# A change to a kernel

A Trainium2 kernel in raw Bass. Each change is traced through the code before it is run; then its result is given, and at the end why.

## The inputs

From the reference program:

~~~python
D_MODEL = 1024
BATCH = 1
SEQ = 256
DEPTH = 2
MEM_LEN = 256
EPS = 1e-6
D_FF = 2816
CONV_WIDTH = 3
CONV_CH = D_MODEL // 2
SWA_HEADS = 8
SWA_KV_HEADS = 2
SWA_HEAD_DIM = 64
WINDOW = 128
MOBA_HEADS = 8
MOBA_KV_HEADS = 4
MOBA_HEAD_DIM = D_MODEL // MOBA_HEADS
MOBA_BLOCK = 256
MOBA_TOPK = 3
MOBA_Q_CHUNK = 16
REL_BUCKETS = 32
REL_MAX_DIST = 128
REL_HEADS = SWA_HEADS
XA_HEADS = 4
XA_HEAD_DIM = 128
XA_W = XA_HEADS * XA_HEAD_DIM
N_EVEN = (DEPTH + 1) // 2
N_ODD = DEPTH // 2
SWA_Q_W = SWA_HEADS * SWA_HEAD_DIM
SWA_KV_W = SWA_KV_HEADS * SWA_HEAD_DIM
EVEN_IN = 3 * CONV_CH + SWA_Q_W + 2 * SWA_KV_W
EVEN_MIX = CONV_CH + SWA_Q_W
MOBA_Q_W = MOBA_HEADS * MOBA_HEAD_DIM
MOBA_KV_W = MOBA_KV_HEADS * MOBA_HEAD_DIM
ODD_IN = MOBA_Q_W + 2 * MOBA_KV_W
DEPTH_2 = 1
CHUNK = 64
D_PLE = 256
D_CONV = 512
CONV_WIDTH_2 = 31
N_HEADS_GLA = 4
D_GLA_K = 256
D_GLA_V = 512
HEAD_K = D_GLA_K // N_HEADS_GLA
HEAD_V = D_GLA_V // N_HEADS_GLA
GATE_RANK = 16
GATE_TAU = 16.0
def setup_inputs(seed=0):
    out = dict(first_inputs(seed))
    for name, value in second_inputs(seed + 1).items():
        if name != "x":
            out[name + "_2"] = value
    return out
def setup_inputs(seed=0):
    import zlib
    import numpy as np
    out = dict(_drawn_inputs(seed))
    spreads = {}
    factors = {'ffn1_norm': 3.516,
     'ev_sinks': 4.247,
     'xa_norm': 8.0,
     'mem_norm': 8.0,
     'ffn2_norm': 5.214,
     'conv_b_2': 3.878,
     'conv_ln_g_2': 3.096,
     'conv_ln_b_2': 8.0,
     'gate_b_2': 3.905,
     'gla_norm_2': 3.432,
     'ffn2_norm_2': 3.567,
     'ple_norm_2': 7.155}
    for name, (base, spread) in spreads.items():
        noise = np.random.default_rng([zlib.crc32(name.encode()), seed]).standard_normal(out[name].shape)
        drawn = base * np.exp(spread * noise) if base else spread * noise
        out[name] = __import__('jax').numpy.asarray(drawn.astype(out[name].dtype))
    for name, factor in factors.items():
        out[name] = (out[name] * factor).astype(out[name].dtype)
    return out
~~~

## The kernel

This version passes the check below. Parts that the changes do not touch are left out, as marked.

~~~python
from contextlib import ExitStack
import numpy as np
import concourse.bass as bass
from concourse import mybir
P = 128
T = 256
NT = T // P
D = 1024
KD = D // P
FF = 2816
UC = 256
BLOCK = 512
NB = 6
LAST_FF = 5 * BLOCK
HALF = 1024
# ... lines 16 to 27 left out
RAW = 3
SPL = 6
# ... lines 30 to 36 left out
CONV_STRIPS = P // CONV_GROUP
# ... lines 38 to 49 left out
VECTORS, COL_OF, _at = [], {}, 0
# ... lines 51 to 57 left out
    COL_OF[_name] = _at
# ... lines 59 to 81 left out
def build(nc, a, out):
    units = []
# ... lines 84 to 107 left out
    def ffn(gate, up, down):
        ffns.append((len(units), gate, up, down))
        ffn_units(gate, up, down)
# ... lines 111 to 160 left out
    n_half = 2 * len(units)
    landed, in_slot = [], [0] * RAW
    for u, (kind, _) in enumerate(units):
        in_slot[u % RAW] += 32 if kind in (PAIRED, BOTH) else 16
        landed.append(in_slot[u % RAW])
    with ExitStack() as ctx:
        def sb(name, shape, dt=F32):
            return ctx.enter_context(nc.sbuf_tensor(name, shape, dt))
        raw = sb("raw", [P, RAW, 2 * HALF])
        w_hi = sb("w_hi", [P, SPL, HALF], F32R)
        w_lo = sb("w_lo", [P, SPL, HALF], F32R)
        x = sb("x", [P, NT, D])
        xT = sb("xT", [P, KD, 2, T], F32R)
        xT_hi, xT_lo = xT[:, :, 0, :], xT[:, :, 1, :]
# ... lines 175 to 193 left out
        table = sb("table", [8, 32])
        bank = ctx.enter_context(nc.psum_tensor("bank", [P, 8, 512], F32))
# ... lines 196 to 210 left out
        mem_in = arena[:, 8192:10240].rearrange("p (t d) -> p t d", t=NT)
# ... lines 212 to 256 left out
        groups_of_pair = 2 * CONV_STRIPS
        strips = [arena[:, at:at + groups_of_pair * STRIP].rearrange("p (g c) -> p g c", c=STRIP) for at in (7268, 2120)]
        def tap_weights(tile):
            m = (memT_lo if tile >= 2 else memT_hi)[:, :, :].rearrange("p k t -> p (k t)").bitcast(F32)
            return m[:, (tile % 2) * HALF:(tile % 2 + 1) * HALF].rearrange("p (j c) -> p j c", c=CONV_GROUP)
# ... lines 262 to 268 stand in the diff
            hi_ready lo_ready half_done
            residual mean_sq mem_rstd_ready mem_normed diag_ready scale_psum scale_ready scaled xT_psum xT_hi_ready xT_lo_ready acc_ready
            gate_done hidden_ready hid_T_ready hidden_hi_ready hidden_lo_ready late_rstd_ready
            q_ready proj_sb nat_sb vT_ready v_psum scores first_rows max_ready exp_ready probs_ready probT_psum probT_even probT_odd
            out_psum y_hi_ready y_lo_ready conv_v_ready conv_ready conv_tap dve_step act_step
            rank_psum decays gla_operands gla_scores score_ready kv_psum states_ready ln_ready
            k_nat_psum k_nat_ready glu_ready glu_stored first_strips_loaded second_strips_loaded conv_psum conv_evac o_square gated pair_summed mean_psum var_in var_psum gate_ready gate_added with_gain last_d first_guess pool_root ple_rstd_ready final_sq_ready final_rstd_ready act_result dve_result""".split()
        sem = {n: ctx.enter_context(nc.semaphore(n)) for n in names}
        raw_ready = [ctx.enter_context(nc.semaphore(f"raw_ready{i}")) for i in range(RAW)]
        block = ctx.enter_context(nc.Block())
        def d_bank(t, n):
# ... lines 280 to 286 left out
        def raw_half(v):
            kind = units[v // 2][0]
            slot = raw[:, (v // 2) % RAW, :]
            hi, lo = w_hi[:, v % SPL, :], w_lo[:, v % SPL, :]
            if kind in (ROWS, WIDE, BOTH):
                return slot[:, (v % 2) * HALF:(v % 2 + 1) * HALF], hi, lo
            if kind == COLS:
                src = slot.rearrange("p (k f) -> p k f", k=KD)[:, :, (v % 2) * P:(v % 2 + 1) * P]
                return src, *(m.rearrange("p (k f) -> p k f", k=KD) for m in (hi, lo))
            if kind == PAIRED:
                src = slot.rearrange("p (h k i d) -> p i k h d", k=KD, h=2, i=2)[:, v % 2]
# ... lines 298 to 305 stand in the diff
            return 8 + 12 * (b - 1) if b else 0
        out_rows = out[0].rearrange("(t p) d -> p t d", p=P)
        @block.sync
        def _(sp):
            def load_x(n):
                part = slice(n * UC, (n + 1) * UC)
                sp.dma_start(x[:, :, part], a["x"][0].rearrange("(t p) d -> p t d", p=P)[:, :, part])\
                    .then_inc(sem[f"x{n}_loaded"], 16)
            def load(u, src, i=None):
                slot = u % RAW
                if u >= RAW:
                    ready = 2 * (u - RAW) + 2
                    sp.wait_ge(sem["lo_ready"], ready if i is None else ready + LOOP_HALVES * i)
                kind = units[u][0]
                if kind == RANK:
                    dst = raw[:, slot, 0:HALF].rearrange("p (k f) -> p k f", k=KD)
                elif kind == PAIRED:
                    for h in range(2):
                        dst = raw[:, slot, h * HALF:(h + 1) * HALF].rearrange("p (k c) -> p k c", k=KD)
                        sp.dma_start(dst, src[:, :, h, :]).then_inc(raw_ready[slot], 16)
                    return
                elif kind == BOTH:
                    dst = raw[:, slot, :].rearrange("p (k w f) -> p w k f", k=4, w=2)
                    for n in range(2):
                        sp.dma_start(dst[:, n], src[n]).then_inc(raw_ready[slot], 16)
                    return
                elif kind == ROWS:
                    dst = raw[:, slot, :].rearrange("p (s n) -> p s n", s=2)
                elif kind == WIDE:
                    dst = raw[:, slot, :].rearrange("p (k f) -> p k f", k=4)
                else:
                    dst = raw[:, slot, :].rearrange("p (k f) -> p k f", k=KD)
                if u == 0:
                    sp.dma_start(col_rows[0:FIRST_ROWS, 0, :], rows_of_vector(a["ffn1_norm"]))\
# ... lines 340 to 350 stand in the diff
                    sp.dma_start(dst[:, 2:4, :], src[:, 2:4, :]).then_inc(raw_ready[slot], 16)
                    for n in range(2, 4):
                        load_x(n)
                    return
                sp.dma_start(dst, src).then_inc(raw_ready[slot], 16)
            u = 0
            done = 0
            while u < len(units):
                if done < len(ffns) and u == ffns[done][0]:
# ... lines 360 to 384 stand in the diff
                    load(u, units[u][1])
                    u += 1
            for n in range(2):
                sp.wait_ge(sem["act_result"], n + 1)
                part = slice(n * 512, (n + 1) * 512)
                sp.dma_start(out_rows[:, 0, part], result[:, 0, part]).then_inc(sem["out_stored"], 16)
            for n, part in enumerate((slice(512, 768), slice(768, D))):
                sp.wait_ge(sem["dve_result"], n + 1)
                sp.dma_start(out_rows[:, 1, part], result[:, 1, part]).then_inc(sem["out_stored"], 16)
            sp.wait_ge(sem["out_stored"], 16 * 6)
        @block.gpsimd
        def _(pool):
# ... lines 397 to 404 left out
            with nc.allow_non_contiguous_dma(reason="1024 values by channel"):
                pool.dma_start(cols[:, FIRST_ROWS:FIRST_COLS], a["mem_norm"].rearrange("(k p) -> p k", p=P))\
                    .then_inc(sem["mem_gain_loaded"], 16)
            pool.wait_ge(sem["table_loaded"], 16)
            starts = bucket_starts()
            for b in range(32):
                lo, hi = 256 - starts[b + 1], 256 - starts[b]
# ... lines 412 to 416 left out
            for name, n, at in VECTORS[2:]:
                if name != "conv_w_2":
                    pool.dma_start(col_rows[at % P:at % P + n, at // P, :], rows_of_vector(a[name]))\
                        .then_inc(sem["vectors_loaded"], 16)
            first_taps = COL_OF["first_taps"] - 2 * P
            pool.dma_start(col_rows[first_taps:first_taps + CONV_TAPS, 2, :], a["conv_w_2"][0, :, 0:P])\
                .then_inc(sem["vectors_loaded"], 16)
            pool.wait_ge(sem["rows_zero"], 1)
            for r in range(CONV_STRIPS):
                taps = a["conv_w_2"][0, r * CONV_STEPS:min((r + 1) * CONV_STEPS, CONV_TAPS), :]
                n = taps.shape[0] * (4 * P // CONV_GROUP)
                pool.dma_start(col_rows[0:n, 1, r * CONV_GROUP:(r + 1) * CONV_GROUP],
                               taps.rearrange("j (s c) -> (j s) c", c=CONV_GROUP)).then_inc(sem["vectors_loaded"], 16)
# ... lines 430 to 504 left out
        def _(act):
            c = Counter(act, sem)
            v_next = [0]
            def split(i=None, v=None):
                v = v_next[0] if v is None else v
                if v >= n_half:
                    return
                slot = (v // 2) % RAW
                if v % 2 == 0 or v == 1:
                    need = landed[v // 2]
                    act.wait_ge(raw_ready[slot], need if i is None else need + 16 * LOOP_HALVES // 2 // RAW * i)
                if v >= SPL:
                    need = v - SPL + 1
                    act.wait_ge(sem["half_done"], need if i is None else need + LOOP_HALVES * i)
                src, hi, _ = raw_half(v)
                act.activation(hi, src, ACT.Copy).then_inc(sem["hi_ready"], 1)
                if i is None:
                    v_next[0] += 1
# ... lines 523 to 533 left out
            def xT_his(gain, hi, by_bank=False, ks=range(KD)):
                for k in ks:
                    if by_bank:
                        if k % 2 == 0:
                            c.next("xT_psum")
                        src = bank[:, 2 + k % 4 // 2, (k % 2) * T:(k % 2 + 1) * T]
                    else:
                        c.next("xT_psum")
                        src = bank[:, k, 0:T]
                    last = act.activation(hi[:, k, :], src, ACT.Copy, scale=gain_of(gain, k))
                    if not by_bank or k % 2:
                        last.then_inc(sem["xT_hi_ready"], 1)
            def norm(gain):
                xT_his(gain, xT_hi, ks=range(4))
                c.next("residual", 3)
                mean_square(0)
                c.next("residual")
# ... lines 551 to 557 stand in the diff
                gate_at = 4 if b else 6
                def silu():
                    act.wait_ge(sem["half_done"], plus(f.v0 + first_half(b) + gate_at, LOOP_HALVES))
                    if f.b0 or b:
                        act.wait_ge(sem["hidden_ready"], plus(2 * (f.b0 + b), 2))
                    if f.late and b == 0:
                        act.wait_ge(sem["late_rstd_ready"], 1)
                    n = UC if b == NB - 1 else BLOCK
                    for t in range(NT):
                        act.activation(act_gate[:, t, 0:n], bank[:, t, 0:n], ACT.Silu, scale=rstd[:, t:t + 1])\
                            .then_inc(sem["gate_done"], 1)
                def hidden_high(tiles, src_tiles):
                    act.wait_ge(sem["hid_T_ready"], plus(f.b0 + b + (1 if b == NB - 1 and tiles.start else 0), 1))
                    act.activation(hid_hi[:, tiles, :], hid_T[:, src_tiles, :], ACT.Copy).then_inc(sem["hidden_hi_ready"], 1)
                if first is not None:
                    first()
                for n in range(n_splits):
# ... lines 575 to 580 stand in the diff
                        hidden_high(slice(4, 6), slice(0, 2))
                if after is not None:
                    after()
                if i is None:
                    v_next[0] = base + n_splits
            def memory_squares():
                act.wait_ge(sem["mem_loaded"], 16)
                for t in range(NT):
                    mean_square(t, mem_in, mem_sq)
            def memory_scale():
                c.next("mem_rstd_ready")
                for t in range(NT):
                    act.activation(mem_in[:, t, :], mem_in[:, t, :], ACT.Copy, scale=mem_rstd[:, t:t + 1])\
                        .then_inc(sem["mem_normed"], 1)
# ... lines 595 to 606 stand in the diff
                    ffn_block(f, 1, first=memory_squares)
                    def memory_part(part):
                        act.wait_ge(sem["mem_gain_loaded"], 16)
                        xT_his(COL_OF["mem"], memT_hi, by_bank=True, ks=range(4 * part, 4 * part + 4))
                    ffn_block(f, 2, first=memory_scale, after=lambda: memory_part(0))
                    ffn_block(f, 3, after=lambda: memory_part(1))
                    ffn_block(f, 4)
                else:
                    with act.Fori(0, NB - 3) as i:
                        ffn_block(f, 1, i)
                    ffn_block(f, NB - 2)
                ffn_block(f, NB - 1)
                assert v_next[0] == f.v0 + FFN_HALVES + LEAD - 1
            def evac(n, dst, b, func=ACT.Copy, src=None):
                act.wait_ge(sem["half_done"], n)
                src = bank[:, b, :] if src is None else src
                act.activation(dst, src, func).then_inc(sem["nat_sb"], 1)
            def evac_nat(n, dst, b, func=ACT.Copy):
# ... lines 625 to 638 left out
            def evac_q(n, b):
                act.wait_ge(sem["half_done"], n)
                act.activation(q_sb[:, 2 * b:2 * b + 2, :], halves(bank[:, b, :]), ACT.Copy).then_inc(sem["q_ready"], 1)
# ... lines 642 to 656 left out
            def probT_copies(groups, which):
                for g in range(len(groups)):
                    c.next("probT_psum")
                    if g % 2 == which:
                        act.activation(probT[:, g, :], bank[:, PROBT_BANK[g], :], ACT.Copy)\
                            .then_inc(sem["probT_even"], 1)
            def y_hi(n_banks, dst):
                for n in range(n_banks):
# ... lines 665 to 696 stand in the diff
            evac_q(v + 2, 0)
            splits(2)
            evac_q(v + 4, 1)
            splits(2)
            evac(v + 6, conv_c[:, 0, :], 6)
# ... lines 702 to 705 left out
            act.activation(swa_vT, bank[:, 5, 0:T], ACT.Copy).then_inc(sem["vT_ready"], 1)
            splits(1)
            c.next("v_psum")
            for t in range(NT):
                last = act.activation(swa_v[:, t, :], bank[:, 7, t * P:(t + 1) * P], ACT.Copy,
# ... lines 711 to 713 left out
            for _ in range(4):
# ... lines 715 to 729 left out
            for n in range(2):
                act.wait_ge(sem["conv_ready"], n + 1)
                act.activation(yT_hi[:, 2 * n:2 * n + 2, :], halves(conv_y[:, n, :]), ACT.Copy).then_inc(sem["y_hi_ready"], 1)
# ... lines 733 to 782 left out
            def second_squares():
# ... lines 784 to 786 left out
                act.dma_start(gain_row[:, :], a["final_norm_2"].rearrange("(a n) -> a n", a=1).to_broadcast([P, D]))\
                    .then_inc(sem["gain_loaded"], 16)
# ... lines 789 to 813 left out
            def strip_loads(pair, name):
                act.wait_ge(sem["glu_stored"], 16 * (pair + 1))
                first = 0 if pair else CONV_STRIPS
# ... lines 817 to 840 left out
            act.activation(k_nat, bank[:, 4, :], ACT.Copy).then_inc(sem["k_nat_ready"], 1)
# ... lines 842 to 865 left out
            for n in range(4):
# ... lines 867 to 872 left out
                act.activation(yT_hi[:, n, :], conv_acc[:, n, :], ACT.Copy).then_inc(sem["y_hi_ready"], 1)
# ... lines 874 to 882 left out
            def square(t, c0, c1, part):
                act.wait_ge(sem["gate_added"], part + 1)
                act.activation(squares[:, t, c0:c1], x[:, t, c0:c1], ACT.Square, scale=1.0 / 32,
                               accum_out=final_sq[:, part:part + 1]).then_inc(sem["final_sq_ready"], 1)
# ... lines 887 to 894 left out
            act.wait_ge(sem["half_done"], n_half)
# ... lines 896 to 910 left out
            for n, part in enumerate(parts):
                act.wait_ge(sem["act_result"], 3 + n)
                act.dma_start(out_rows[:, 1, part], result[:, 1, part]).then_inc(sem["out_stored"], 16)
        @block.vector
        def _(dve):
            c = Counter(dve, sem)
            v_next = [0]
# ... lines 918 to 920 left out
            def split(i=None, v=None):
                v = v_next[0] if v is None else v
                if v >= n_half:
                    return
                dve.wait_ge(sem["hi_ready"], v + 1 if i is None else v + 1 + LOOP_HALVES * i)
                src, hi, lo = raw_half(v)
                dve.tensor_tensor(lo, src, hi.bitcast(F32), ALU.subtract).then_inc(sem["lo_ready"], 1)
                if i is None:
                    v_next[0] += 1
# ... lines 930 to 944 left out
            def rstd_of_both(done="dve_step"):
                c.next("mean_sq", 2)
                rsqrt(rstd, mean_sq, small[:, 4:6], small[:, 6:8], done)
# ... lines 948 to 977 left out
            def first_norm():
                dve.wait_ge(sem["gain_loaded"], 16)
                for t in range(NT):
                    for n in range(2):
                        part = slice(n * 512, (n + 1) * 512)
# ... lines 983 to 987 left out
                link(dve.tensor_tensor(rstd, rstd, first_rstd, ALU.mult), "late_rstd_ready")
# ... lines 989 to 995 left out
            def residual_part(t, n, scale):
                part = x[:, t, n * 512:(n + 1) * 512]
# ... lines 998 to 1005 left out
            def hidden_product(f, b, i):
                n = UC if b == NB - 1 else BLOCK
                done = 8 if b and b < NB - 1 else (4 if b else 8)
                dve.wait_ge(sem["half_done"], f.v0 + first_half(b) + done if i is None
                            else f.v0 + first_half(b) + done + LOOP_HALVES * i)
                for t in range(NT):
                    ready = 2 * (f.b0 + b) + t + 1
                    dve.wait_ge(sem["gate_done"], ready if i is None else ready + 2 * i)
                    up = bank[:, t, UC:2 * UC] if b == NB - 1 else bank[:, 2 + t, :]
                    dve.scalar_tensor_tensor(hidden[:, t, 0:n], up, rstd[:, t:t + 1], act_gate[:, t, 0:n],
                                             ALU.mult, ALU.mult).then_inc(sem["hidden_ready"], 1)
                ready = 2 * (f.b0 + b) + 2
                dve.wait_ge(sem["hidden_ready"], ready if i is None else ready + 2 * i)
            def hidden_transposes(b, rows):
                g = 32
                n_tiles = 2 if b == NB - 1 else 4
# ... lines 1022 to 1026 left out
                                             by_block[q * g:(q + 1) * g, c_, :, 0:n_tiles, :])
                if rows[-1] == 3:
                    last.then_inc(sem["hid_T_ready"], 1)
            def hidden_low(f, b, i):
                ready = f.b0 + b + 1
                dve.wait_ge(sem["hidden_hi_ready"], ready if i is None else ready + i)
# ... lines 1033 to 1043 stand in the diff
                if late:
                    second_norm()
                if b:
                    hidden_low(f, b - 1, i)
                n = 1
                if b == NB - 1:
                    for n in range(1, 4):
                        split(i, base + n)
                    hidden_product(f, b, i)
                    hidden_transposes(b, (0, 1, 2, 3))
                    split(i, base + 4)
                    hidden_low(f, b, i)
                    for n in range(5, 8):
                        split(i, base + n)
                    if before_residual is not None:
                        before_residual()
                    add_residual(0.5, between=lambda: split(i, base + 8))
# ... lines 1061 to 1066 stand in the diff
                    hidden_transposes(b, (0, 1))
                    if b:
                        split(i, base + 9)
                    hidden_transposes(b, (2, 3))
                    for n in range(10, n_splits):
                        split(i, base + n)
                if after is not None:
                    after()
                if i is None:
                    v_next[0] = base + n_splits
# ... lines 1077 to 1087 stand in the diff
                    ffn_block(f, 1, after=memory_rstd)
                    def memory_part(part):
                        dve.wait_ge(sem["mem_gain_loaded"], 16)
                        xT_los(COL_OF["mem"], memT_hi, memT_lo, by_bank=True, ks=range(4 * part, 4 * part + 4))
                    ffn_block(f, 2, after=lambda: memory_part(0))
                    ffn_block(f, 3, after=lambda: memory_part(1))
                    ffn_block(f, 4)
                else:
                    with dve.Fori(0, NB - 2) as i:
                        ffn_block(f, 1, i)
                ffn_block(f, NB - 1, before_residual=vector_columns if n_ffn[0] == 1 else None)
                return f.v0 + FFN_HALVES
            def halves(m):
                return m.rearrange("p (s t) -> p s t", s=2)
            def logits(groups, sinks, biased):
                for g, (t, heads, nk) in enumerate(groups):
                    c.next("scores")
                    nh = len(heads)
                    m = slice(4 * g, 4 * g + nh)
# ... lines 1107 to 1144 left out
            def y_lo(n_banks, dst):
                for n in range(n_banks):
                    c.next("y_hi_ready")
                    lo, src, hi = dst(n)
                    dve.tensor_tensor(lo, src, hi.bitcast(F32), ALU.subtract).then_inc(sem["y_lo_ready"], 1)
            def memory_rstd():
                c.next("mean_sq", 2)
                rsqrt(mem_rstd, mem_sq, small[:, 4:6], small[:, 6:8], done="mem_rstd_ready")
            def vector_columns():
                c.next("vectors_psum")
                link(dve.tensor_copy(cols[:, FIRST_COLS:N_COLS], bank[:, 2, FIRST_COLS:N_COLS]))
                g, final = COL_OF["ffn1_2"], COL_OF["final"]
# ... lines 1157 to 1173 stand in the diff
            for n in range(2):
                link(dve.memset(conv_v[:, n, 0:2], 0.0))
            dve.wait_ge(sem["sinks_loaded"], 16)
            link(dve.tensor_scalar(neg_sink, sink, -1.0, None, ALU.mult))
            split()
# ... lines 1179 to 1184 left out
            def conv_taps(n):
                y = halves(conv_y[:, n, :])
                w = COL_OF["conv_w"]
# ... lines 1188 to 1231 left out
            end = v + 8
# ... lines 1233 to 1248 left out
            end = cross(0, end)
            norm(COL_OF["ffn2"], scale=1.0, n_done=end)
            end = ffn()
            norm(COL_OF["ffn1"] + KD, scale=0.5, n_done=end)
            end = ffn()
# ... lines 1254 to 1284 left out
            end = cross(1, v + 9)
            norm(COL_OF["ffn2"] + KD, scale=1.0, n_done=end)
            end = ffn()
            norm("both", scale=0.5, n_done=end)
            end = ffn(late=True)
# ... lines 1290 to 1386 left out
            for n in range(2):
                dve.wait_ge(sem["nat_sb"], NAT_BEFORE_2 + 7 + n)
                part = o_nat[:, :, n * T:(n + 1) * T]
                dve.tensor_tensor(part, part, g_r[:, :, n * T:(n + 1) * T], ALU.mult).then_inc(sem["gated"], 1)
# ... lines 1391 to 1399 left out
            dve.tensor_tensor(centred[:, :, :], conv_acc[:, :, :], bank[:, 1, None, 0:T].to_broadcast([P, 4, T]),
                              ALU.subtract).then_inc(sem["var_in"], 1)
# ... lines 1402 to 1430 left out
            end = ffn()
# ... lines 1432 to 1434 left out
            dve.wait_ge(sem["gain_loaded"], 32)
            link(dve.tensor_scalar(gain_row[:, :], gain_row[:, :], -ROOT_SCALE, None, ALU.mult))
            dve.wait_ge(sem["half_done"], n_half - 4)
            def gated(t, c0, c1, d):
                gate = ple_gate[:, t, c0:c1]
                dve.wait_ge(sem["gate_ready"], 2 * t + c0 // 512 + 1)
                link(dve.tensor_tensor(gate, gate, d, ALU.mult))
                dve.tensor_tensor(x[:, t, c0:c1], x[:, t, c0:c1], gate, ALU.add).then_inc(sem["gate_added"], 1)
            def with_gain(t, c0, c1, part):
                dve.wait_ge(sem["gate_added"], part + 1)
# ... lines 1445 to 1482 left out
        def _(pe):
            c = Counter(pe, sem)
            v_next = [0]
            def split_ready(v, i):
                pe.wait_ge(sem["lo_ready"], v + 1 if i is None else v + 1 + LOOP_HALVES * i)
# ... lines 1488 to 1529 left out
            def nat_unit(b, xs):
                v = take()
                split_ready(take(), None)
                slot = v % SPL
# ... lines 1534 to 1564 left out
                        last.then_inc(sem["xT_psum"], 1)
            def rest_of_x():
                c.next("residual", 2)
                for t in range(NT):
                    x_transposes(t, range(4, KD))
# ... lines 1570 to 1597 left out
            def ffn(late=False, first_up=None, first_transposes=None):
                v0, b0 = 2 * ffns[n_ffn[0]][0], NB * n_ffn[0]
# ... lines 1600 to 1610 left out
                def gate_up(b, i=None, before_up=None):
                    v = v0 + first_half(b)
                    ready = 2 * (b0 + b)
                    pe.wait_ge(sem["gate_done"], ready if i is None else ready + 2 * i)
                    if b == NB - 1:
                        pe.wait_ge(sem["hidden_ready"], ready)
                    for n in range(4):
                        block_half(v + n, 0, n, i)
                    if b == NB - 1:
                        return
                    pe.wait_ge(sem["hidden_ready"], ready if i is None else ready + 2 * i)
                    if before_up is not None:
# ... lines 1623 to 1625 left out
                def down(b, i=None, v=None, between=None):
                    ready = b0 + b + 1
                    pe.wait_ge(sem["hidden_lo_ready"], ready if i is None else ready + i)
                    if b == NB - 1:
                        last_rows(v, HID, 4)
                        return
                    for s in range(4):
                        row_half(v + s, d_bank, HID, s, b == 0 and i is None and s == 0, False, i)
                        if s == 1 and between is not None:
                            between()
# ... lines 1636 to 1660 stand in the diff
                if first_up is not None:
                    first_up()
                def down_first():
                    if first_up is not None:
                        c.next("y_lo_ready")
# ... lines 1666 to 1668 left out
                if n_ffn[0] == 1:
                    for b in range(2, NB - 1):
# ... lines 1671 to 1674 left out
                else:
                    with pe.Fori(0, NB - 3) as i:
                        gate_up(2, i)
                        down(1, i, v0 + first_half(2) + 8)
                gate_up(NB - 1)
                v = v0 + first_half(NB - 1) + 4
                down(NB - 2, None, v, between=vectors if n_ffn[0] == 1 else None)
                down(NB - 1, None, v + 4)
                v_next[0] = v0 + FFN_HALVES
# ... lines 1684 to 1715 left out
            def vectors():
                pe.wait_ge(sem["hidden_ready"], 2 * (NB - 1))
                pe.wait_ge(sem["vectors_loaded"], 16 * (len(VECTORS) - 2 + CONV_STRIPS))
# ... lines 1719 to 1723 left out
            def memory(part):
                if part == 0:
                    c.next("mem_normed", 2)
                pe.wait_ge(sem["hidden_ready"], 2 * (3 + part))
                for k in range(4 * part, 4 * part + 4):
                    for t in range(NT):
                        at = (k % 2) * T + t * P
                        last = pe.transpose(bank[:, 2 + k % 4 // 2, at:at + P], mem_in[:, t, k * P:(k + 1) * P], ident[:, :])
                    if k % 2:
                        last.then_inc(sem["xT_psum"], 1)
# ... lines 1734 to 1740 left out
            def keep_busy(n):
                for _ in range(n):
                    pe.transpose(bank[:, 5, 0:P], ident[:, :], ident[:, :])
            pe.wait_ge(sem["pool_const"], 4)
            keep_busy(6)
            pe.wait_ge(sem["first_gains_loaded"], 16)
            pe.transpose(bank[:, 7, T:T + FIRST_ROWS], col_rows[0:FIRST_ROWS, 0, :], ident[0:FIRST_ROWS, 0:FIRST_ROWS])\
                .then_inc(sem["first_gains_psum"], 1)
            keep_busy(1)
            def first_transposes(part):
                pe.wait_ge(sem[f"x{part}_loaded"], 16)
                for k in (2 * part, 2 * part + 1):
# ... lines 1753 to 1762 stand in the diff
            col_unit(6, X)
            col_unit(7, X)
            pe.wait_ge(sem["scale_ready"], 1)
            for b in (4, 5):
                transposed(take(), bank[:, b, 0:T], X)
# ... lines 1768 to 1880 left out
            pe.wait_ge(sem["rank_loaded"], 16)
# ... lines 1882 to 2045 left out
~~~

## The check

Each version is built for the chip and then run in the instruction-level simulator with its race detector on. The run must end, and the outputs must be finite and agree with the reference within bounds. A version can fail by a data race, a semaphore race, a deadlock, NaN or inf, wrong values, a read of memory that it has not written, or a refusal by the build. The simulator fills memory that was never written with NaN and refuses most reads of bytes that still belong to an earlier tile.

## Change 1, to the kernel above

~~~diff
--- before.py
+++ after.py
@@ -262,7 +262,7 @@
         spread_dram = nc.dram_tensor("spread_dram", [8, 384], F32).ap()
         shift_dram = nc.dram_tensor("shift_dram", [P, 8, 512], F32).ap()
         glu_dram = nc.dram_tensor("glu_dram", [4 * P, GLU_WIDTH], F32).ap()
-        names = """vectors_loaded first_gains_loaded mem_gain_loaded first_gains_psum x0_loaded x1_loaded x2_loaded x3_loaded first0_loaded first1_loaded second_part_loaded first_hi_ready first_lo_ready mem_loaded table_loaded sinks_loaded gain_loaded rank_loaded
+        names = """vectors_loaded first_gains_loaded mem_gain_loaded first_gains_psum x0_loaded x1_loaded x2_loaded x3_loaded first0_loaded first1_loaded first2_loaded second_part_loaded first_hi_ready first_lo_ready mem_loaded table_loaded sinks_loaded gain_loaded rank_loaded
             p_loaded spread_stored spread_shifted bias_loaded out_stored
             pool_const spread_ready bias_masked gla_const rank_zero rows_zero tap_diags
             vectors_psum cols_ready
@@ -298,8 +298,8 @@
                 return src, *(m.rearrange("p (k h d) -> p k h d", k=KD, h=2) for m in (hi, lo))
             return slot[:, (v % 2) * 512:(v % 2 + 1) * 512], hi[:, 0:512], lo[:, 0:512]
         def first_tile(k):
-            part = slice(k * BLOCK, (k + 1) * BLOCK)
-            return raw[:, 0, part], w_hi[:, 0, part], w_lo[:, 0, part]
+            part = slice(k % 2 * BLOCK, (k % 2 + 1) * BLOCK)
+            return raw[:, 0, k * BLOCK:(k + 1) * BLOCK], w_hi[:, k // 2, part], w_lo[:, k // 2, part]
         FFN_HALVES = 8 + 12 * (NB - 2) + 10
         LOOP_HALVES = 2 * 6
         def first_half(b):
@@ -340,11 +340,8 @@
                         .then_inc(sem["first_gains_loaded"], 16)
                     for k in range(2):
                         load_x(k)
-                        if k == 0:
-                            sp.dma_start(dst[:, 0:1, :], src[:, 0:1, :]).then_inc(sem["first0_loaded"], 16)
-                            sp.dma_start(dst[:, 1:2, :], src[:, 1:2, :]).then_inc(sem["first1_loaded"], 16)
-                        else:
-                            sp.dma_start(dst[:, 2:4, :], src[:, 2:4, :]).then_inc(raw_ready[slot], 16)
+                    sp.dma_start(dst[:, 2:3, :], src[:, 2:3, :]).then_inc(sem["first2_loaded"], 16)
+                    sp.dma_start(dst[:, 3:4, :], src[:, 3:4, :]).then_inc(raw_ready[slot], 16)
                     return
                 if u == 1:
                     sp.dma_start(dst[:, 0:2, :], src[:, 0:2, :]).then_inc(sem["second_part_loaded"], 16)
@@ -360,25 +357,27 @@
                     _, gate, up, down = ffns[done]
                     done += 1
                     gate_v, up_v = (m.rearrange("(k p) f -> p k f", p=P) for m in (gate, up))
-                    first_units = 4
+                    single = 1 if u == 0 else 0
+                    first_units = 4 + 6 * single
                     for n in range(first_units):
                         load(u + n, units[u + n][1])
+                        if u == 0 and n == 5:
+                            sp.dma_start(mem_in[:, :, :], a["mem"][0].rearrange("(t p) d -> p t d", p=P))\
+                                .then_inc(sem["mem_loaded"], 16)
                     if u == 0:
-                        sp.dma_start(mem_in[:, :, :], a["mem"][0].rearrange("(t p) d -> p t d", p=P))\
-                            .then_inc(sem["mem_loaded"], 16)
                         sp.dma_start(sink, a["ev_sinks"].to_broadcast([P, 8])).then_inc(sem["sinks_loaded"], 16)
                         sp.dma_start(gain_row[:, :], a["final_norm"].rearrange("(a n) -> a n", a=1).to_broadcast([P, D]))\
                             .then_inc(sem["gain_loaded"], 16)
                         sp.wait_ge(sem["rank_zero"], 1)
                         sp.dma_start(rank_w[P - GATE_RANK:P, :], a["gate_w_up_2"][0]).then_inc(sem["rank_loaded"], 16)
-                    with sp.Fori(0, NB - 2) as i:
-                        c0 = i * BLOCK + BLOCK
+                    with sp.Fori(0, NB - 2 - single) as i:
+                        c0 = i * BLOCK + BLOCK * (1 + single)
                         for n, (w, k) in enumerate(((gate_v, 0), (gate_v, 4), (up_v, 0), (up_v, 4))):
                             load(u + first_units + n, w[:, k:k + 4, bass.ds(c0, BLOCK)], i)
                         for n in range(2):
-                            r0 = i * BLOCK + n * UC
+                            r0 = i * BLOCK + BLOCK * single + n * UC
                             load(u + first_units + 4 + n, down[bass.ds(r0, UC), :].rearrange("(s p) n -> p s n", p=P), i)
-                    for n in range(first_units + 6 * (NB - 2), FFN_HALVES // 2):
+                    for n in range(4 + 6 * (NB - 2), FFN_HALVES // 2):
                         load(u + n, units[u + n][1])
                     u += FFN_HALVES // 2
                 else:
@@ -551,7 +550,7 @@
                 mean_square(1)
                 xT_his(gain, xT_hi, ks=range(4, KD))
                 split()
-            def ffn_block(f, b, i=None, first=None, after=None, opened=0):
+            def ffn_block(f, b, i=None, first=None, after=None, behind=None):
                 base = f.v0 + first_half(b) + LEAD
                 plus = (lambda k, n: k if i is None else k + n * i)
                 n_splits = 8 if b == 0 else (9 if b == NB - 1 else 12)
@@ -575,6 +574,8 @@
                     if n == gate_at:
                         silu()
                     split(i, base + n)
+                    if behind is not None and n == behind[0]:
+                        behind[1]()
                     if n == 0 and b:
                         hidden_high(slice(0, 4), slice(0, 4))
                     if n == 4 and b == NB - 1:
@@ -595,12 +596,12 @@
             class Ffn:
                 pass
             n_ffn = [0]
-            def ffn(first=None, late=False):
+            def ffn(first=None, late=False, behind=None):
                 f = Ffn()
                 f.v0, f.b0, f.late = 2 * ffns[n_ffn[0]][0], NB * n_ffn[0], late
                 assert v_next[0] == f.v0 + LEAD
                 n_ffn[0] += 1
-                ffn_block(f, 0, first=first)
+                ffn_block(f, 0, first=first, behind=behind)
                 if n_ffn[0] == 6:
                     y_hi(1, lambda n: (yT_hi[:, 0:2, :], halves(bank[:, 5, :])))
                 if n_ffn[0] == 1:
@@ -665,32 +666,38 @@
                     c.next("out_psum")
                     d, s = dst(n)
                     act.activation(d, s, ACT.Copy).then_inc(sem["y_hi_ready"], 1)
-            with nc.allow_non_contiguous_dma(reason="32 x 8 table"):
-                act.dma_start(table[:, :], a["rel_bias"].rearrange("b h -> h b")).then_inc(sem["table_loaded"], 16)
+            first_src = units[0][1]
+            first_dst = raw[:, 0, :].rearrange("p (k f) -> p k f", k=4)
+            act.dma_start(first_dst[:, 0:1, :], first_src[:, 0:1, :]).then_inc(sem["first0_loaded"], 16)
+            act.dma_start(first_dst[:, 1:2, :], first_src[:, 1:2, :]).then_inc(sem["first1_loaded"], 16)
             act.wait_ge(sem["pool_const"], 3)
             act.activation(table_start[:, :], unit_sq[:, 0:1], ACT.Copy)
+            def first_tile_hi(k):
+                act.wait_ge(raw_ready[0] if k == 3 else sem[f"first{k}_loaded"], 16)
+                src, hi, _ = first_tile(k)
+                act.activation(hi, src, ACT.Copy).then_inc(sem["hi_ready" if k % 2 else "first_hi_ready"], 1)
+            first_tile_hi(0)
             act.wait_ge(sem["cols_ready"], 1)
             xT_his(COL_OF["ffn1"], xT_hi, ks=range(0, 2))
-            for k in range(2):
-                act.wait_ge(sem[f"first{k}_loaded"], 16)
-                src, hi, _ = first_tile(k)
-                act.activation(hi, src, ACT.Copy).then_inc(sem["hi_ready" if k else "first_hi_ready"], 1)
-            v_next[0] = 1
+            first_tile_hi(1)
             xT_his(COL_OF["ffn1"], xT_hi, ks=range(2, 4))
-            split()
+            first_tile_hi(2)
+            first_tile_hi(3)
             act.wait_ge(sem["second_part_loaded"], 16)
             src, hi, _ = raw_half(2)
             act.activation(hi, src, ACT.Copy).then_inc(sem["hi_ready"], 1)
             act.wait_ge(raw_ready[1], landed[1])
             src, hi, _ = raw_half(3)
             act.activation(hi, src, ACT.Copy).then_inc(sem["hi_ready"], 1)
-            xT_his(COL_OF["ffn1"], xT_hi, ks=range(4, KD))
             v_next[0] = 4
             split()
+            with nc.allow_non_contiguous_dma(reason="32 x 8 table"):
+                act.dma_start(table[:, :], a["rel_bias"].rearrange("b h -> h b")).then_inc(sem["table_loaded"], 16)
+            xT_his(COL_OF["ffn1"], xT_hi, ks=range(4, KD))
             def first_squares():
                 for t in range(NT):
                     mean_square(t)
-            ffn(first_squares)
+            ffn(behind=(1, first_squares))
             norm(COL_OF["mix"])
             v = v_next[0] - LEAD
             splits(3)
@@ -1033,11 +1040,9 @@
                 tiles, src = (slice(4, 6), slice(0, 2)) if b == NB - 1 else (slice(0, 4), slice(0, 4))
                 dve.tensor_tensor(hid_lo[:, tiles, :], hid_T[:, src, :], hid_hi[:, tiles, :].bitcast(F32), ALU.subtract)\
                     .then_inc(sem["hidden_lo_ready"], 1)
-            def ffn_block(f, b, i=None, late=False, first=None, after=None, before_residual=None):
+            def ffn_block(f, b, i=None, late=False, behind=None, after=None, before_residual=None):
                 base = f.v0 + first_half(b) + LEAD
                 n_splits = 8 if b == 0 else (9 if b == NB - 1 else 12)
-                if first is not None:
-                    first()
                 if late:
                     first_norm()
                 split(i, base)
@@ -1061,6 +1066,8 @@
                 else:
                     for n in range(1, 8):
                         split(i, base + n)
+                        if behind is not None and n == behind[0]:
+                            behind[1]()
                     hidden_product(f, b, i)
                     if b:
                         split(i, base + 8)
@@ -1077,11 +1084,11 @@
             class Ffn:
                 pass
             n_ffn = [0]
-            def ffn(late=False, first=None):
+            def ffn(late=False, behind=None):
                 f = Ffn()
                 f.v0, f.b0 = 2 * ffns[n_ffn[0]][0], NB * n_ffn[0]
                 n_ffn[0] += 1
-                ffn_block(f, 0, late=late, first=first)
+                ffn_block(f, 0, late=late, behind=behind)
                 if n_ffn[0] == 6:
                     y_lo(1, lambda n: (yT_lo[:, 0:2, :], halves(bank[:, 5, :]), yT_hi[:, 0:2, :]))
                 if n_ffn[0] == 1:
@@ -1157,17 +1164,21 @@
                 link(dve.tensor_tensor(both_gains, cols[:, g:g + KD], cols[:, final:final + KD], ALU.mult), "cols_ready")
             dve.wait_ge(sem["first_gains_psum"], 1)
             link(dve.tensor_copy(cols[:, 0:FIRST_ROWS], bank[:, 7, T:T + FIRST_ROWS]), "cols_ready")
+            def first_tile_lo(k):
+                dve.wait_ge(sem["hi_ready" if k % 2 else "first_hi_ready"], k // 2 + 1)
+                src, hi, lo = first_tile(k)
+                dve.tensor_tensor(lo, src, hi.bitcast(F32), ALU.subtract)\
+                    .then_inc(sem["lo_ready" if k % 2 else "first_lo_ready"], 1)
+            first_tile_lo(0)
             xT_los(COL_OF["ffn1"], xT_hi, xT_lo, ks=range(0, 2))
-            for k in range(2):
-                dve.wait_ge(sem["hi_ready" if k else "first_hi_ready"], 1)
-                src, hi, lo = first_tile(k)
-                dve.tensor_tensor(lo, src, hi.bitcast(F32), ALU.subtract).then_inc(sem["lo_ready" if k else "first_lo_ready"], 1)
-            v_next[0] = 1
+            first_tile_lo(1)
             xT_los(COL_OF["ffn1"], xT_hi, xT_lo, ks=range(2, 4))
+            first_tile_lo(2)
+            first_tile_lo(3)
+            v_next[0] = 2
             splits(3)
             xT_los(COL_OF["ffn1"], xT_hi, xT_lo, ks=range(4, KD))
-            split()
-            end = ffn(first=rstd_of_both)
+            end = ffn(behind=(1, rstd_of_both))
             norm(COL_OF["mix"], scale=0.5, n_done=end, q_factor=0.125)
             diagonal()
             v = v_next[0] - LEAD
@@ -1636,25 +1647,26 @@
                 def first_halves(n_half):
                     v = v0 + n_half
                     n, b = 2 * (n_half // 4) + n_half % 2, 2 * (n_half // 2 % 2)
-                    if first_transposes is not None and n_half == 0:
-                        pe.wait_ge(sem["first_lo_ready"], 1)
-                    else:
+                    by_tile = first_transposes is not None and n_half < 2
+                    if not by_tile:
                         split_ready(v, None)
-                    for t in range(NT):
-                        for kk in range(2):
+                    for kk in range(2):
+                        if by_tile:
+                            if kk == 0:
+                                pe.wait_ge(sem["first_lo_ready"], n_half + 1)
+                            else:
+                                split_ready(v, None)
+                        for t in range(NT):
                             if b == 0 and t == 0:
                                 c.next("xT_lo_ready")
-                            if first_transposes is not None and (n_half, t, kk) == (0, 0, 1):
-                                split_ready(v, None)
                             last = block_tile(v, b, t, 2 * n + kk, kk)
                     last.then_inc(sem["half_done"], 1)
                 for n in range(8):
-                    if n == 2:
-                        if first_transposes is not None:
-                            first_transposes(2)
-                            first_transposes(3)
-                        else:
-                            rest_of_x()
+                    if n == 2 and first_transposes is None:
+                        rest_of_x()
+                    if n == 3 and first_transposes is not None:
+                        first_transposes(2)
+                        first_transposes(3)
                     first_halves(n)
                 if late:
                     c.skip("residual", 4)
@@ -1753,10 +1765,9 @@
                     for t in range(NT):
                         x_transposes(t, (k,))
             first_transposes(0)
-            keep_busy(4)
+            keep_busy(2)
             first_transposes(1)
             c.next("cols_ready")
-            keep_busy(1)
             ffn(first_transposes=first_transposes)
             two_units()
             scale_broadcast(5)
~~~

### Trace

1. Hunks in order.
 - Names: adds semaphore `first2_loaded`.
 - `first_tile(k)`: the raw part stays at k*512. Tiles 0 and 1 use w_hi/w_lo slot 0, tiles 2 and 3 slot 1, each at (k%2)*512.
 - `load` for u == 0: x0 and x1 loads, then tiles 2 and 3 as separate DMAs (`first2_loaded`, `raw_ready[0]`). Tiles 0 and 1 leave SP.
 - Weight loop: for u == 0, `first_units` is 10, the loop makes 3 trips with c0 and r0 one block later, and the `mem_in` DMA follows n == 5.
 - ACT `ffn_block`/`ffn`: `behind` hook after a split. The ACT prologue is reordered, issues first0/first1, and moves the `table` DMA later.
 - DVE: the same hook, `first_tile_lo`, `v_next[0] = 2`, and `splits(3)` now followed directly by `ffn`.
 - PE: `first_halves` loops kk outside t, `first_transposes(2)` and `(3)` move to n == 3, and keep_busy counts drop.

2. Weight layout. For kind WIDE, `raw_half(0)` takes raw columns 0:1024 to w_hi[:, 0, :], and `raw_half(1)` takes 1024:2048 to w_hi[:, 1, :]. `first_tile(2)` reads raw 1024:1536 and writes w_hi[:, 1, 0:512]; `first_tile(3)` reads 1536:2048 and writes w_hi[:, 1, 512:1024]. The tiles together equal halves 0 and 1. The old function would have put tile 2 in slot 0's row beyond its 1024 columns, so the new one is needed and correct.

3. Raw slot 0 counts. `landed[0]` is 16 for a WIDE unit. The old `raw_ready[0]` increment was one DMA over tiles 2:4; the new one is one DMA over 3:4. The count stays 16, and later `landed` values hold. Tile 2 waits for `first2_loaded` at 16 through `sem[f"first{k}_loaded"]`; k == 3 uses `raw_ready[0]`. Reuse of slot 0 by u = 3 waits `lo_ready` >= 2. Do those two increments cover all four tiles? DVE increments: tile 0 `first_lo_ready` 1, tile 1 `lo_ready` 1, tile 2 `first_lo_ready` 2, tile 3 `lo_ready` 2. `lo_ready` 2 is incremented by tile 3's subtract, in order after tile 2's on DVE's strict FIFO, and tile 3 waited for `hi_ready` 2. Raw tile 2 was read by ACT before ACT's tile 3, and by DVE before tile 3. Both reads finish ahead under in-order completion. The same form existed for tile 0 before tile 1. That closes it.

4. ACT increments. `hi_ready`: tile 1 gives 1, tile 3 gives 2, half 2 gives 3, half 3 gives 4, and `split()` on v = 4 gives 5. Afterwards `v_next` = 5. The old prologue was: tile 1, `split()` (v=1), half 2, half 3, then v=4. `first_hi_ready` reaches 2, and DVE waits k//2+1 = 1, 1, 2, 2. Correct. ACT `ffn` asserts `v_next[0] == f.v0 + LEAD`, so LEAD is 5 if the passing code held; it also reached 5. The assert holds.

5. DVE counts. Old: `v_next` 1, `splits(3)` covered 1, 2, 3, `split()` covered 4, ending at 5. New: `v_next` 2, `splits(3)` covers 2, 3, 4, ending at 5. `split` v=4 waits `hi_ready` >= 5, which ACT supplies before its `xT_his(4..7)`. The DVE xT_los(4..7) waits for those later. `lo_ready` after the prologue: 1, 2, 3, 4, 5. Equal to v+1 for each.

6. `xT` chain. PE: `first_transposes(0)`, `first_transposes(1)`, `c.next("cols_ready")`, then `ffn`. ACT `xT_his(0,2)`, `(2,4)`, `(4,8)` consume `xT_psum` 1..8 in order. `first_transposes(2)` and `(3)` write banks 4..7 of `bank[:, k, 0:T]`. Moved from before n == 2 to before n == 3. Which halves need k >= 4? In `first_halves(n_half)`, b = 2*(n_half//2 % 2): n_half 0,1 use b=0; 2,3 use b=2; 4,5 b=0; 6,7 b=2. n = 2*(n_half//4) + n_half%2.
 The xT tiles used are 2*n + kk: n_half 0 has n=0, tiles 0,1; n_half 1 has n=1, tiles 2,3; n_half 2 has n=0, tiles 0,1 into banks b=2,3; n_half 3 has n=1, tiles 2,3; n_half 4 has n=2, tiles 4,5. So tiles 4..7 are first needed at n_half 4, and the move is numerically harmless.

7. `xT_lo_ready` waits. `if b == 0 and t == 0: c.next("xT_lo_ready")` runs twice per half for n_half 0,1,4,5, once per kk: 8 waits. Old order for t=0: kk 0, then 1. New order kk 0 t 0, kk 0 t 1, kk 1 t 0, kk 1 t 1. The kk-th wait precedes tile 2n+kk for both t. Still k+1 for tile k.

8. Accumulation order. For n_half 0, kk 0 writes banks b+0 and b+1, then kk 1 does. Two t values use separate banks (`block_tile(v, b, t, 2*n+kk, kk)`), so the first matmul flag in one bank does not clear the other. `block_tile`'s body is left out, but the tile index k == 0 opens each bank, being first there in both orders. The gate accumulates in banks 0,1 and the up in banks 2,3.

9. PE waits for weights. For n_half 0: kk 0 waits `first_lo_ready` >= 1, kk 1 `split_ready(0)`, which is `lo_ready` >= 1 (tile 1). For n_half 1: kk 0 waits `first_lo_ready` >= 2 (tile 2), kk 1 `lo_ready` >= 2 (tile 3). v = 1 uses slot 1, where the tiles were written. Good. `lo_ready` >= 1 cannot be met early, since only DVE increments it.

10. Does a deadlock arise around halves 2 to 4? ACT after tile 3 waits `second_part_loaded`, half 3, half 4 (v=4 < SPL, so no `half_done` wait). Then `xT_his(4..)` waits `xT_psum` 5, supplied by PE before n=3. PE reaches there after n_half 2, which needs `lo_ready` 3, supplied by DVE `splits(3)`. DVE's split 2 needs `hi_ready` 3. `raw_half(4)` is unit 2 and SP loads it without waiting, as u < RAW. No cycle.
 At n_half 4 PE needs `xT_lo_ready` 5; DVE `xT_los(4..)` follows `splits(3)`. Fine.

11. PSUM collisions. `first_transposes(2)` writes bank 4 and up while PE matmuls use banks 0..3. When did `bank[:, k, 0:T]` for k=0..3 get read? Half 0 needs xT tiles 0 and 1 but writes banks 0 and 1: `xT_lo_ready` 1 orders DVE and ACT reads of bank 0. With new order, kk 0 t 1 writes bank 1 after only the first `xT_lo_ready` wait. The `xT` transpose of k=1 sits in `bank[:, 1, 0:T]`, read by ACT `xT_his` k=1 and DVE `xT_los` k=1.
 In the old order, t=0 ran both kk, taking both waits, before t=1 wrote bank 1. In the new order the write of bank 1 at kk=0, t=1 follows `xT_lo_ready` >= 1 only. Does another wait cover it?

12. Follow that. ACT: tile 0 hi, then hi k=0, k=1, then tile 1 hi. DVE: `first_tile_lo(0)`, then `xT_los` k=0, k=1, then tile 1 lo. PE at kk=0 waits `first_lo_ready` >= 1 (before both xT_los) and `xT_lo_ready` >= 1. `split_ready(0)`, i.e. `lo_ready` >= 1, which would follow xT_los k=1, comes only at kk=1. So PE's bank 1 write is unordered with DVE's read of bank 1 for k=1, if the transposes sit in bank k and the block matmul for t=1 writes bank 1.

13. Are those banks certain? ACT source without `by_bank` is the printed `src = bank[:, k, 0:T]`. `silu` reads `bank[:, t, 0:n]` for n = 512, and `hidden_product` reads up from `bank[:, 2 + t, :]`, so gate t=1 is bank 1, columns 0:512, and overlaps columns 0:256. `gate_up` passes b=0 for gate and `first_halves` passes b=0 or 2. `xT_los` is left out, but low = scaled source minus high must read the same source, since `xT_lo` is not derivable from `xT_hi`. Could `xT_los` increment only every second k? `c.next` is taken 8 times and norm needs 8 counts for KD = 8 tiles; with fewer increments PE would hang, so each k increments once.

14. Could the earlier `c.next("cols_ready")` close it? That counter is raised by DVE's `link(..., "cols_ready")` before `xT_los`. Could `first_transposes(1)` close it? Its waits are `x1_loaded` only, into banks 2 and 3. Neither closes bank 1. The 1-count window is real: after `xT_lo_ready` = 1 PE issues t=0 then t=1, while DVE runs its k=1 subtract on bank 1. The hidden part of `block_tile` takes `c.next` nowhere in the printed call, as the wait sits at the caller.
 Also bank 3: n_half 2 comes after `xT_lo_ready` 4, so banks 2 and 3 are free.

15. Remaining places. SP loop for u == 0: 10 units plus 3 trips of 6 is 28; the tail range starts at 4+24 = 28. Trip 0 has c0 = 1024 (block 2) and r0 = 512 (down of block 1), against static units 4..9. In the loop, `ready` for u=10 is 2*(10-3)+2 = 16, plus 12*i. It matches. ACT squares at `behind` n == 1 and DVE rstd at n == 1 both precede `silu` at n == 6 and `hidden_product`; DVE's wait on `mean_sq` needs ACT split 6, with `half_done` 1 available. `mem_in` waits nothing new. The `table` DMA moves later; pool waits for it, without a cycle in the printed lines.

16. Weighing: the counts, weight slots and loop bounds close. Reordering the loops in `first_halves` lets PE write bank 1 while DVE may still read the transposed tile k=1 there. The Trainium skill's PSUM page says two engines on one bank and quadrant at once raise a collision and must be semaphore-guarded by bank. No semaphore orders these two, so the race detector should report it early in the first FFN. The residual doubt lies in the left-out `block_tile` and `xT_los` bodies. The forecast is a data race.

Verdict before the run: it fails with a data race (chance of passing: 10 in 100).

### Result

The version failed with a data race.

~~~text
PsumBankConflict: PSUM bank conflict (core 0): PE WRITE(bank) and the earlier Activation READ(bank) both use PSUM bank 1, partitions 0-31, and nothing orders them: the earlier instruction is Activation instruction #6 and engine PE is only synchronized with Activation instructions through #5.
Prior Instruction I-1014 : ACT Activation wait:S[xT_psum]>=2 out=[dt.float32r@xT_set+512:[[4096, 128], [1, 256]]] in=[dt.float32@bank_set+512:[[4096, 128], [1, 256]], 0, dt.float32@cols_set+1:[[304, 128], [1, 1]], 0] func=ActivationFunctionType.Copy  update:S[xT_hi_ready]++1
Current Instruction I-5690 :  PE Matmult out=[dt.float32@bank_set+512:[[4096, 128], [1, 512]]] in=[dt.float32r@w_hi_set:[[6144, 128], [1, 512]], dt.float32r@xT_set+128:[[4096, 128], [1, 128]]] start_tensor_calc=True stop_tensor_calc=False tile_size=(128, 128) tile_position=(0, 0) 
~~~

## Trying a fix

Steps 11 to 14 found this. The PE Matmult into `bank_set+512`, bank 1, is the write for `kk` 0, `t` 1; the prior instruction is ACT's `xT_his` copy of k=1, behind `xT_psum` 2. The message names ACT's read, where the steps stress DVE's.

~~~diff
--- before.py
+++ after.py
@@ -1658,5 +1658,5 @@
                                 split_ready(v, None)
                         for t in range(NT):
-                            if b == 0 and t == 0:
+                            if b == 0 and kk == 0:
                                 c.next("xT_lo_ready")
                             last = block_tile(v, b, t, 2 * n + kk, kk)
~~~

The second `xT_lo_ready` wait now precedes the first write of bank 1, in every FFN, and likely covers both ACT's and DVE's k=1 reads. Each half with `b` 0 still takes two counts, before `kk` 1. No cycle appears: DVE finishes `xT_los` 0:2 before tile 1 and 2:4 before tile 2. The remaining risk is a second fault among the moved loads and transposes, or in left-out bodies. Chance of passing: 85 in 100.

The patched version failed with a data race.

~~~text
RaceCondition: Single-core race (core 0)
READ(small) without proper synchronization with prior op WRITE(small) which is DVE instruction #29, but this READ is only synchronized with DVE instructions through #17.
Prior Instruction I-3060 : DVE TensorScalarPtr wait:S[dve_step]>=10 out=[dt.float32@small_set+2:[[256, 128], [1, 2]]] in=[dt.float32@small_set+4:[[256, 128], [1, 2]], 1.5, dt.float32@small_set+2:[[256, 128], [1, 2]]] op0=AluOpType.add reverse0=False op1=AluOpType.mult reverse1=False apply_transpose=False is_tensor_scalar_addr=False is_scalar_tensor_tensor=True is_tensor_tensor_scan=False negate_second_output=False  update:S[dve_step]++1
[cut]
~~~

### A second try, on top of the first

The bank fault no longer shows; another, which it hid, does. The message is cut before the reader. DVE #29 is the last `rsqrt` step, writing `small` columns 2 and 3, likely `rstd`. By the printed order DVE #17 is the subtract of half 5, #18 that of half 6, and `rstd_of_both` follows as #19 to #29. The reader is likely ACT's first `Silu`, whose scale is `rstd`. It waits for `half_done` 6, which reaches back through `lo_ready` 6 to #17 only. The line `end = ffn(behind=(1, rstd_of_both))` moved the steps behind half 6; before the change they preceded half 5 and that chain covered them. ACT needs its own signal for #29. A semaphore of its own keeps the moved hook, where a move ahead of half 5 would undo it.

~~~diff
--- before.py
+++ after.py
@@ -266,5 +266,5 @@
             p_loaded spread_stored spread_shifted bias_loaded out_stored
             pool_const spread_ready bias_masked gla_const rank_zero rows_zero tap_diags
-            vectors_psum cols_ready
+            vectors_psum cols_ready first_rstd_ready
             hi_ready lo_ready half_done
             residual mean_sq mem_rstd_ready mem_normed diag_ready scale_psum scale_ready scaled xT_psum xT_hi_ready xT_lo_ready acc_ready
@@ -560,4 +560,6 @@
                     if f.b0 or b:
                         act.wait_ge(sem["hidden_ready"], plus(2 * (f.b0 + b), 2))
+                    else:
+                        act.wait_ge(sem["first_rstd_ready"], 1)
                     if f.late and b == 0:
                         act.wait_ge(sem["late_rstd_ready"], 1)
@@ -1179,5 +1181,5 @@
             splits(3)
             xT_los(COL_OF["ffn1"], xT_hi, xT_lo, ks=range(4, KD))
-            end = ffn(behind=(1, rstd_of_both))
+            end = ffn(behind=(1, lambda: rstd_of_both("first_rstd_ready")))
             norm(COL_OF["mix"], scale=0.5, n_done=end, q_factor=0.125)
             diagonal()
~~~

Only block 0 of the first FFN takes the `else`, so the one increment matches one wait. `gate_done` then carries the order back to DVE's `hidden_product`. ACT gives the squares after its second split, well before `silu`, so no cycle arises. `rsqrt` already takes another name in `memory_rstd`. The risk is how the left-out `link` counts a foreign semaphore, or a third hidden fault; both weigh less than the closed order. Chance of passing: 80 in 100.

The patched version passed the check.

The run confirms that the two patches together pass, and shows no third fault; it tests no hunk of the second alone, and the patched version was not run on a chip. They cure both faults and keep the moved hook. `kk == 0` orders more than needed: halves 1, 4 and 5 take their second count before `kk` 0, `t` 1, whose bank is already in use, and give up that overlap. That `Silu` was the reader, and how `link` counts, rest on a cut message and left-out lines.

## Why change 1 failed

The Trainium skill's PSUM page decides the first fault: two engines on one bank and quadrant must be ordered, whatever the addresses. Before the change, `t` 0 took both counts of `xT_lo_ready` before `t` 1 first wrote its bank. A chip would be harmed too: a collision error or wrong reads if the accesses overlap, or tile 1 overwritten before it is read (not run).

The second fault has its own rule: a semaphore value orders only what its producer did before the increment that reached it, and what the producer's own waits had by then ordered before it. Work moved behind that chain needs a later value, a signal of its own or another ordered path to its reader. On a chip `Silu` could likewise take an old `rstd` (not run).

The trace in hindsight. The forecast of a data race was right; steps 11 and 12 decided it. Step 11 names both k=1 reads of bank 1, and step 12 carries on with DVE's alone; ACT's was exposed by the same missing count.

Step 1 is wrong that `splits(3)` is now followed directly by `ffn`: `xT_los` for k=4..7 still stands between them. Step 15 is wrong that `mem_in` waits nothing new: its DMA formerly followed the load of unit 3 (`lo_ready` 2) and now follows that of unit 5 (`lo_ready` 6), which only delays it.

Step 15 is also false on the order of `rstd`: ACT squares and DVE rstd "both precede `silu` at n == 6". Nothing ordered DVE's part before `silu`. The trace missed this second fault; the first try's run showed a race on `small` that fits it, and the patched version, with `first_rstd_ready`, passes. The first message settles that `block_tile` writes bank 1 for t=1, inferred in steps 8 and 13; the body of `xT_los` stayed a guess.

To carry over. When a loop nest is swapped around semaphore waits, recount for each PSUM bank which wait precedes its first write, against every engine's last read of that bank. When a producer's work moves past an increment through which a consumer was ordered after it, recount whether the consumer's semaphore value still implies it.
